# A change to a kernel

A Trainium2 kernel in Tile. Each change is traced through the code before it is run; then its result is given, and at the end why.

## The inputs

From the reference program:

~~~python
D_MODEL = 1024
BATCH = 1
SEQ = 2048
DEPTH = 1
HEAD_DIM = 64
N_HEADS_TOTAL = D_MODEL // HEAD_DIM
N_ATT_HEADS = N_HEADS_TOTAL // 2
N_RWKV_HEADS = N_HEADS_TOTAL - N_ATT_HEADS
ATT_WIDTH = N_ATT_HEADS * HEAD_DIM
RWKV_WIDTH = N_RWKV_HEADS * HEAD_DIM
MIX_WIDTH = ATT_WIDTH + RWKV_WIDTH
ROPE_DIM = HEAD_DIM // 4
ROPE_THETA = 500000.0
DILATED_PATTERNS = ((128, 1), (512, 4), (2048, 16))
SEQ_ALIGN = functools.reduce(math.lcm, [w for w, _ in DILATED_PATTERNS])
DECAY_LORA = 64
AAA_LORA = 64
GATE_LORA = 128
ATT_COLS = 3 * ATT_WIDTH
SHIFT_COLS = 3 * RWKV_WIDTH + DECAY_LORA + AAA_LORA + GATE_LORA
IN_COLS = ATT_COLS + SHIFT_COLS
FFN_HIDDEN = -(-8 * D_MODEL // (3 * 256)) * 256
ALPHA = (2.0 * DEPTH) ** 0.25
BETA = (8.0 * DEPTH) ** -0.25
LN_EPS = 1e-5
GN_EPS = 64e-5
L2_EPS = 1e-6
DECAY_SCALE = math.exp(-0.5)
kernel_name = 'hymba_dilated_attn_rwkv7_deepnorm'
~~~

The reference program's inputs, by name, type and shape:

~~~text
x: float32 [1, 2048, 1024]
positions: int32 [1, 2048]
w_in: float32 [1, 1024, 3328]
w_out: float32 [1, 1024, 1024]
mu_shift: float32 [1, 1792]
w0: float32 [1, 512]
w_decay_up: float32 [1, 64, 512]
a0: float32 [1, 512]
w_aaa_up: float32 [1, 64, 512]
w_gate_up: float32 [1, 128, 512]
k_k: float32 [1, 512]
k_a: float32 [1, 512]
r_k: float32 [1, 8, 64]
gn_g: float32 [1, 512]
gn_b: float32 [1, 512]
ln_mix_g: float32 [1, 1024]
ln_mix_b: float32 [1, 1024]
w_ffn_gate: float32 [1, 1024, 2816]
w_ffn_up: float32 [1, 1024, 2816]
w_ffn_down: float32 [1, 2816, 1024]
ln_ffn_g: float32 [1, 1024]
ln_ffn_b: float32 [1, 1024]
~~~

## The kernel

This version passes the check below. Parts that the changes do not touch are left out, as marked.

~~~python
import math
from contextlib import ExitStack
import numpy as np
import concourse.bass as bass
import concourse.tile as tile
from concourse import mybir
F32 = mybir.dt.float32
F32R = mybir.dt.float32r
I32 = mybir.dt.int32
U32 = mybir.dt.uint32
AF = mybir.ActivationFunctionType
ALU = mybir.AluOpType
AX = mybir.AxisListType
PSUM = bass.MemoryType.PSUM
DRAM = bass.MemoryType.DRAM
T = 2048
D = 1024
NQ = 4
UT = 256
NU = T // UT
NCU = UT // 128
QT = 512
KT = D // 128
AW = 512
# ... lines 25 to 28 left out
NH = FH // 128
WK, WB, WR, WN, IO = 2, 3, 4, 1, 4
FREE0, FREE1 = 14, 96
ALPHA = 2.0 ** 0.25
# ... lines 33 to 38 left out
_IN = [
    ("x", (1, T, D)), ("positions", (1, T)), ("w_in", (1, D, 3328)), ("w_out", (1, D, D)),
    ("mu_shift", (1, RWC)), ("w0", (1, 512)), ("w_decay_up", (1, 64, 512)), ("a0", (1, 512)),
    ("w_aaa_up", (1, 64, 512)), ("w_gate_up", (1, 128, 512)), ("k_k", (1, 512)), ("k_a", (1, 512)),
    ("r_k", (1, 8, 64)), ("gn_g", (1, 512)), ("gn_b", (1, 512)), ("ln_mix_g", (1, D)),
# ... lines 44 to 50 stand in the diff
    _CO[_n] = (_o, _o + _w)
    _o += _w
CWID = _o
def _constants():
    p = np.arange(128)
    c = np.zeros((128, CWID), np.float32)
    def put(name, a):
        lo, hi = _CO[name]
        c[:, lo:lo + a.shape[1]] = a
    put("ident", np.eye(128))
    s, t1 = p[:, None], np.arange(129)[None, :] - 1
    put("tri", ((s > 63) & (s <= t1)).astype(np.float32) - ((s > t1) & (s <= 63)).astype(np.float32))
    q, k = p[:, None], p[None, :]
# ... lines 64 to 71 stand in the diff
    put("invf", np.repeat(invf, 16)[:, None])
    put("sel", (k // 64 == p[:, None]))
    m = np.concatenate([(k > q), (k >= q), (k >= q)], 1).astype(np.uint32)
    return c, m
def _arrays(inputs):
    arrays = {}
    for name, shape in _IN:
        a = np.asarray(inputs[name])
        assert a.shape == shape, name
        arrays[name] = a
    c, m = _constants()
    h = np.arange(8)[:, None] * 64
    part = [(h + np.arange(a, b)).ravel() for a, b in ((0, 8), (8, 16), (16, 32), (32, 48), (48, 64))]
    order = np.concatenate(part)
    arrays.update(x_t=arrays["x"][0].T, cst=c, msk=m.reshape(128, -1),
                  w_qk=arrays["w_in"][0][:, np.concatenate([order, AW + order])])
    return {n: np.ascontiguousarray(a) for n, a in arrays.items()}
FAST = True
NPE = 1
SPLIT = [((0, 1), (0, 1)), ((2, 3), (0, 1))]
class Layer:
    def __init__(self, tc, io):
        self.tc, self.nc, self.io = tc, tc.nc, io
        self.ctx = ExitStack()
        nc = self.nc
        dr = self.ctx.enter_context(tc.tile_pool(name="scratch", bufs=1, space=DRAM))
# ... lines 98 to 107 left out
        nc.sync.dma_start(self.c, io["cst"])
        self.ident = self.cst("ident")
    def cst(self, name):
        lo, hi = _CO[name]
        return self.c[:, lo:hi]
    def split(self, src, hi, lo, h_eng="act", l_eng="dve"):
        nc = self.nc
        if h_eng == "act":
            nc.scalar.copy(hi, src)
        elif h_eng == "pool":
            nc.gpsimd.tensor_copy(hi, src)
        else:
            nc.vector.tensor_copy(hi, src)
        e = nc.vector if l_eng == "dve" else nc.gpsimd
        e.tensor_tensor(lo, src, hi.bitcast(F32), op=ALU.subtract)
    def rope_tables(self):
        nc, tc = self.nc, self.tc
        with tc.tile_pool(name="rope", bufs=1) as p:
# ... lines 126 to 128 left out
            pos = self.io["positions"]
# ... lines 130 to 132 left out
            nc.vector.tensor_scalar(ang, ang, self.cst("invf"), None, op0=ALU.mult)
            parts, rest = [], TWO_PI
            for _ in range(3):
                e = math.floor(math.log2(rest)) - 6
                v = math.floor(rest / 2.0 ** e) * 2.0 ** e
                parts.append(v)
                rest -= v
            parts.append(rest)
# ... lines 141 to 164 left out
            def put(i, o):
                nc.sync.dma_start(self.cs_d[i].rearrange("f (g j) -> (f g) j", j=128), o)
# ... lines 167 to 173 left out
    def recurrent(self):
        nc, tc, io = self.nc, self.tc, self.io
        C = 128
        tri, e2 = self.cst("tri")[:, 0:129], self.cst("e2")
        with ExitStack() as es:
            def pool(name, bufs, **kw):
                return es.enter_context(tc.tile_pool(name=name, bufs=bufs, **kw))
# ... lines 181 to 188 left out
            rp = pool("rraw", 3)
            sm = pool("rsmall", 3)
            k1 = pool("rk1", 1)
# ... lines 192 to 194 left out
            cm = es.enter_context(tc.tile_pool(name="rcm", bufs=2, space=PSUM))
# ... lines 196 to 206 left out
            def rotate(y, Q, out):
                for a in range(4):
                    c0 = Q * QT + a * 128
# ... lines 210 to 230 left out
            def group(Q, kind, g):
                cols_ = slice(Q * QT, (Q + 1) * QT)
                w, c0 = {"r": (w_in, RW0 + g * 128), "v": (w_in, 2 * AW + g * 128),
# ... lines 234 to 236 left out
                for k0 in range(0, KT, WK):
                    wh = wp.tile([128, WK, 128], F32R, name="wrh", bufs=WB)
                    wl = wp.tile([128, WK, 128], F32R, name="wrl", bufs=WB)
                    raw = wp.tile([128, WK, 128], F32, name="wraw", bufs=WR)
                    nc.sync.dma_start(raw, w[128 * k0:128 * (k0 + WK), c0:c0 + 128].rearrange("(k p) c -> p k c", p=128))
                    self.split(raw, wh, wl, "act", "pool")
                    for i in range(WK):
# ... lines 244 to 247 left out
                        for a in range(WN):
                            p = slice(a * QT // WN, (a + 1) * QT // WN)
                            nc.tensor.matmul(y[:, p], wh[:, i], h[:, p], start=k == 0 and a == 0, stop=False)
                            nc.tensor.matmul(y[:, p], wh[:, i], l[:, p], start=False, stop=False)
                            nc.tensor.matmul(y[:, p], wl[:, i], h[:, p], start=False, stop=k == KT - 1 and a == WN - 1)
                if kind in "qk":
                    src = y
                    if g == 0:
                        yc = rp.tile([128, QT], F32, name="yc", bufs=1)
                        nc.scalar.copy(yc, y)
                        src = rp.tile([128, QT], F32, name="yq", tag="io", bufs=IO)
                        rotate(yc, Q, src)
                    h = rp.tile([128, QT], F32R, name="qh", tag="io", bufs=IO)
                    l = rp.tile([128, QT], F32R, name="ql", tag="io", bufs=IO)
                    if kind == "q":
                        nc.scalar.activation(h, src, AF.Copy, scale=-0.125)
                        nc.vector.scalar_tensor_tensor(l, src, -0.125, h.bitcast(F32), op0=ALU.mult, op1=ALU.subtract)
                        dsts = (self.q_d[:, 0:64], h), (self.q_d[:, 64:128], l)
                    else:
                        self.split(src, h, l)
# ... lines 268 to 274 left out
                else:
                    ys = rp.tile([128, QT], F32, name="ys", tag="io", bufs=IO)
                    nc.scalar.copy(ys, y)
                    if kind == "r":
                        nc.sync.dma_start(self.y_d[g * 128:(g + 1) * 128, 1 + Q * QT:1 + (Q + 1) * QT], ys)
                    else:
                        pool, tag = (mm, "mm") if at_[0] > FREE1 else (yp, "y")
                        t = pool.tile([128, 4, 128], F32, name="vt", tag=tag)
                        for a in range(4):
                            nc.tensor.transpose(t[:, a], ys[:, a * 128:(a + 1) * 128], self.ident)
                        vs = rp.tile([128, 4, 128], F32, name="vs", tag="io", bufs=IO)
                        nc.scalar.copy(vs, t)
                        nc.sync.dma_start(self.v_d[cols_, g * 128:g * 128 + 128].rearrange("(a p) c -> p a c", p=128), vs)
            def cols(name, n):
                t = k1.tile([128, n], F32, name="p_" + name)
                nc.sync.dma_start(t, io[name].rearrange("o (g p) -> p (o g)", p=128) if name != "r_k"
                                  else io[name].rearrange("o (g a) c -> (a c) (o g)", a=2))
                return t
            sel = self.cst("sel")[0:2]
            HC = 8 * NCU
            GA = k2.tile([128, HC, 128], F32, name="GA")
            TN = k2.tile([128, HC, 64], F32, name="TN")
            TT_ = [(k2, k1)[i].tile([128, HC, 128], F32, name=f"TT{i}") for i in range(2)]
            GS = [k1.tile([128, 3, 128], F32, name=f"gs{i}") for i in range(8)]
            S = {hp: k1.tile([128, 128], F32, name=f"S{hp}") for hp in range(4)}
            tw = k1.tile([65, UT], F32, name="tw")
            prevfac = {}
            gsn = [0]
            def mixed(g, Q, out):
                raw = rp.tile([128, UT + 1], F32, name="raw")
                nc.sync.dma_start(raw, self.y_d[g * 128:(g + 1) * 128, Q * UT:(Q + 1) * UT + 1])
                nc.scalar.mul(out, raw[:, 1:], mu1[:, g:g + 1])
                nc.vector.scalar_tensor_tensor(out, raw[:, 0:UT], mu[:, g:g + 1], out, op0=ALU.mult, op1=ALU.add)
                return out
            def tmp(name, n=UT):
                return tp.tile([128, UT + NCU], F32, name=name, tag="t")[:, 0:n]
            def transposes(src):
                t = mm.tile([128, NCU, 128], F32, name="tr", tag="mm")
                for c in range(NCU):
                    nc.tensor.transpose(t[:, c], src[:, c * C:(c + 1) * C], self.ident)
                return t
            def prep(Q):
                u = dict(at=[], rt=[], bt=[], kt=[], fac=[])
                zl = mixed(12, Q, gp.tile([128, UT], F32, name="zl"))
                nc.scalar.activation(tw[0:64], zl[0:64], AF.Tanh)
                zg = mixed(13, Q, tmp("zg"))
                sg = gp.tile([128, UT], F32, name="sg", bufs=3)
                nc.scalar.activation(sg, zg, AF.Tanh, scale=0.5)
# ... lines 323 to 325 left out
                u["bs"] = bs = sm.tile([128, NCU, 8], F32, name="bs")
                th = []
                for c in range(NCU):
# ... lines 329 to 331 left out
                    nc.scalar.activation(t, pw, AF.Tanh, scale=0.5)
                    nc.gpsimd.tensor_scalar(t, t, 1.0, 1.0, op0=ALU.mult, op1=ALU.add)
                    th.append(t)
# ... lines 335 to 337 left out
            def pair(Q, hp, zl, th, u):
                pc = slice(hp * 128, hp * 128 + 128)
                one = slice(hp, hp + 1)
# ... lines 341 to 343 left out
                nc.scalar.copy(u["vn"][:, :, pc], transposes(zv))
                sq = tmp("sq")
                nc.scalar.activation(sq, zk, AF.Square, scale=kk_[:, one])
                pq = mm.tile([128, NCU, 2], F32, name="pq", tag="mm")
                for c in range(NCU):
                    nc.tensor.matmul(pq[:, c], sq[:, c * C:(c + 1) * C], e2, start=True, stop=True)
                nq = sm.tile([128, NCU, 2], F32, name="nq")
                nc.vector.tensor_scalar(nq, pq, L2_EPS * L2_EPS, None, op0=ALU.max)
                rn = sm.tile([128, NCU, 2], F32, name="rn")
                nc.gpsimd.tensor_tensor(rn, nq, mexp[:, 0:2 * NCU].rearrange("p (a b) -> p a b", a=NCU), op=ALU.pow)
                pr = mm.tile([2, NCU, 128], F32, name="pr", tag="mm")
                for c in range(NCU):
                    nc.tensor.transpose(pr[:, c], rn[:, c], self.ident)
                rr = sm.tile([2, UT], F32, name="rr", bufs=2)
                nc.scalar.copy(rr, pr.rearrange("p a b -> p (a b)"))
                pb = mm.tile([128, UT], F32, name="pb", tag="mm")
                nc.tensor.matmul(pb, sel, rr, start=True, stop=True)
                P = tmp("P", 129 * NCU).rearrange("p (a b) -> p a b", a=NCU)
                Pi = tmp("Pi", 129 * NCU).rearrange("p (a b) -> p a b", a=NCU)
                pl = mm.tile([128, 2, 256], F32, name="pl", tag="mm")
                for c in range(NCU):
                    nc.tensor.matmul(pl[:, c, 0:129], th[c][:, pc], tri, start=True, stop=True)
                nc.scalar.activation(P, pl[:, :, 0:129], AF.Exp, scale=-0.5 * DSC)
                nc.scalar.activation(Pi, pl[:, :, 0:129], AF.Exp, scale=0.5 * DSC)
                pa = mm.tile([128, UT], F32, name="pa", tag="mm")
                nc.tensor.matmul(pa, wa[64:128, pc], zl[64:128], start=True, stop=True)
                ta = tmp("ta")
                nc.scalar.activation(ta, pa, AF.Tanh, bias=a0h[:, one], scale=0.5)
# ... lines 372 to 378 left out
                at = up.tile([128, UT], F32, name="at")
                nc.vector.tensor_tensor(v4(at), v4(kk), P[:, :, 0:128], op=ALU.mult)
                rt = up.tile([128, UT], F32, name="rt")
# ... lines 382 to 384 left out
                bt = up.tile([128, UT], F32, name="bt")
                nc.vector.scalar_tensor_tensor(v4(bt), v4(b1), -0.5, Pi[:, :, 1:129], op0=ALU.mult, op1=ALU.mult)
                kt = up.tile([128, UT], F32, name="kt")
# ... lines 388 to 391 left out
                for c in range(NCU):
                    nc.tensor.matmul(ps[:, c], rk[:, c * C:(c + 1) * C], e2, start=True, stop=True)
                nc.vector.tensor_copy(u["bs"][:, :, 2 * hp:2 * hp + 2], ps)
                fac = sm.tile([128, NCU], F32, name="fac", bufs=12)
                last = sm.tile([128, 1], F32, name="last", bufs=10)
# ... lines 397 to 403 left out
                for n, t in (("at", at), ("rt", rt), ("bt", bt), ("kt", kt), ("fac", fac)):
                    u[n].append(t)
            def invert_blocks(Q, u):
                TT = TT_[Q % 2]
                for hp in range(4):
                    for h in range(2):
                        rows = slice(64 * h, 64 * h + 64)
# ... lines 411 to 418 left out
                for b in range(4):
                    rows = slice(32 * b, 32 * b + 32)
# ... lines 421 to 438 left out
                for b in range(4):
                    rows = slice(32 * b, 32 * b + 32)
                    nc.sync.dma_start(TT[rows, :, rows], nd[1, :, b].rearrange("x c t -> c x t"))
                return nd
            def invert_merge(Q, nd):
                TT = TT_[Q % 2]
                for b in range(3):
                    rows = slice(32 * b, 32 * b + 32)
# ... lines 447 to 450 left out
                X = cm.tile([128, HC, 32], F32, name="X", tag="cm")
# ... lines 452 to 468 left out
                for q in range(HC // 8):
                    X = cm.tile([128, 8, 64], F32, name="X6", tag="cm")
# ... lines 471 to 479 left out
            def chunk_products(Q, c, hp, u):
# ... lines 481 to 488 left out
                for h in range(2):
                    rows = slice(64 * h, 64 * h + 64)
# ... lines 491 to 512 left out
                            nc.tensor.matmul(R[:, 2 * i:2 * i + 2].rearrange("p a b -> p (a b)"), u["at"][hp][:, cs], S[hp],
                                             start=True, stop=False)
# ... lines 515 to 660 left out
    def attention(self):
        nc, tc, io = self.nc, self.tc, self.io
        amask = self.cst("amask")
        with ExitStack() as es:
            def pool(name, bufs):
                return es.enter_context(tc.tile_pool(reuse_waits="tile", name=name, bufs=bufs))
            qk0 = pool("qk0", 2)
            sp = pool("sp2", 5)
            vp = pool("vp", 2)
            tp_ = pool("tp2", 6)
            mp = pool("mp", 2)
# ... lines 672 to 677 left out
            ps_c = es.enter_context(tc.tile_pool(reuse_waits="tile", name="ps_c", bufs=1, space=PSUM))
            def blocks(p):
                out = []
                for j in range(16):
                    if p == 0:
                        out.append((slice(128 * j, 128 * j + 128), slice(128 * max(j - 1, 0), 128 * j + 128), j > 0))
                    elif p == 1:
                        r, n = j // 4, j % 4
                        end = min(512 * (n + 1) + r, T)
                        out.append((slice(512 * n + r, end, 4), slice(512 * max(n - 1, 0) + r, end, 4), n > 0))
                    else:
                        out.append((slice(j, T, 16), slice(j, T, 16), False))
                return out
            def pair_loads(hp):
                Qs, Kh, Kl = [], [], []
                qk = (qk0, qk1)[hp % 2]
                for h in (2 * hp, 2 * hp + 1):
# ... lines 695 to 698 left out
                    for half in range(2):
                        rows = slice(half * 64, half * 64 + 64)
                        nc.sync.dma_start(a[rows].bitcast(F32), self.kh_d[h])
                        nc.sync.dma_start(b[rows].bitcast(F32), self.kl_d[h])
                    Qs.append(q)
                    Kh.append(a)
                    Kl.append(b)
                return Qs, Kh, Kl
            def load_v(hp, p):
                v = vp.tile([128, 16, 128], F32, name="v")
                cols = slice(hp * 128, hp * 128 + 128)
                if p == 0:
                    nc.sync.dma_start(v, self.v_d[:, cols].rearrange("(n j) c -> j n c", j=128))
                elif p == 1:
                    src = self.v_d[:, cols].rearrange("(n i r) c -> r i n c", i=128, r=4)
                    for r in range(4):
                        nc.sync.dma_start(v[:, 4 * r:4 * r + 4], src[r])
# ... lines 716 to 722 stand in the diff
                per = 4 if p == 2 else 2
                w = 128 if p == 2 else 256
                bl = blocks(p)
                probs = {}
                def scores(j0):
                    for h in range(2):
                        s = ps_s.tile([128, per, w], F32, name="s")
                        e = sp.tile([128, per, w], F32, name="e")
                        for i in range(per):
                            j = j0 + i
                            qsl, ksl, prev = bl[j]
                            c0 = 0 if (prev or p == 2) else 128
                            nc.tensor.matmul(s[:, i, c0:], Qs[h][:, qsl], Kh[h][:, ksl], start=True, stop=False)
# ... lines 736 to 744 stand in the diff
                    for h in range(2):
                        t = ps_t.tile([128, 4, 128], F32, name="t")
                        used = []
                        for b in range(per):
                            kb = b0 + b
                            todo = [(kb, 128 if p != 2 else 0, 2 * b if p != 2 else b)]
                            if p != 2 and kb + 1 < 16 and bl[kb + 1][2]:
                                todo.append((kb + 1, 0, 2 * b + 1))
                            for j, c, slot in todo:
                                e, i = probs[h, j]
                                nc.tensor.transpose(t[:, slot], e[:, i, c:c + 128], self.ident)
                                used.append(slot)
                        n = max(used) + 1
                        ts = tp_.tile([128, 4, 128], F32, name="ts")
                        if h == 0:
                            nc.scalar.copy(ts[:, :n], t[:, :n])
                        else:
                            nc.vector.tensor_copy(ts[:, :n], t[:, :n])
                        out.append(ts)
                    return out
                def gather(J, pT):
                    acc = ps_o.tile([128, 4, 128], F32, name="acc")
                    q0 = 4 * J
                    def mm(kb, slot, n, qs, start, stop):
                        for h in range(2):
                            rows = slice(64 * h, 64 * h + 64)
                            nc.tensor.matmul(acc[rows, qs:qs + n], v[:, kb, rows], pT[kb // per][h][:, slot:slot + n],
# ... lines 772 to 802 left out
                else:
                    scores(0)
                    for i in range(8):
                        if i < 7:
                            scores(2 * i + 2)
                        pT[i] = transposed(2 * i)
# ... lines 809 to 841 stand in the diff
                nc.vector.reciprocal(ls, ls)
                nc.vector.tensor_tensor(w, w, ls[:, None, :].to_broadcast([128, 3, 32]), op=ALU.mult)
                if True:
                    ft = ps_c.tile([96, 128], F32, name="ft", tag="cv")
                    nc.tensor.transpose(ft, w.rearrange("p a b -> p (a b)"), self.ident)
                    fs = mp.tile([96, 128], F32, name="fs")
# ... lines 848 to 850 left out
                for Q in range(NQ):
                    cols = slice(Q * QT, (Q + 1) * QT)
                    us = []
                    for p in range(3):
                        u = fp.tile([128, QT], F32, name="u", bufs=3)
                        if hp < 3 or Q >= NPE:
                            f = fp.tile([128, QT], F32, name="f", bufs=6)
                            src = self.f_d[hp, p]
                            for h in range(2):
                                s = src[h:h + 1, cols]
                                nc.sync.dma_start(f[64 * h:64 * h + 64], bass.AP(tensor=s.tensor, offset=s.offset,
                                                                                 ap=[[0, 64], [1, QT]]))
                            (nc.vector if p == 2 else nc.gpsimd).tensor_tensor(u, os_[p][:, cols], f, op=ALU.mult)
                        else:
                            g = ps_s.tile([128, 4, 128], F32, name="g", tag="s")
                            for n in range(4):
                                for h in range(2):
                                    nc.tensor.matmul(g[64 * h:64 * h + 64, n], w4[:, p, h, 4 * Q + n:4 * Q + n + 1].to_broadcast([128, 64]),
                                                     self.ident, start=True, stop=True)
                            g = g.rearrange("p a b -> p (a b)")
                            if p == 0:
                                f = fp.tile([128, QT], F32, name="f", bufs=6)
                                nc.scalar.copy(f, g)
                                nc.gpsimd.tensor_tensor(u, os_[p][:, cols], f, op=ALU.mult)
                            else:
                                nc.vector.tensor_tensor(u, os_[p][:, cols], g, op=ALU.mult)
                        us.append(u)
                    if hp < 3 or Q >= NPE:
                        nc.gpsimd.tensor_tensor(us[0], us[0], us[1], op=ALU.add)
                        nc.vector.tensor_tensor(us[0], us[0], us[2], op=ALU.add)
                    else:
                        nc.vector.tensor_tensor(us[1], us[1], us[2], op=ALU.add)
                        nc.vector.tensor_tensor(us[0], us[0], us[1], op=ALU.add)
# ... lines 884 to 895 stand in the diff
        self.nc.sync.dma_start(t, bass.AP(tensor=a.tensor, offset=a.offset, ap=[[0, 128], [1, D]]))
        return t
    def norm(self, sp, t, g, b, eps, mexp, fast=False):
        nc = self.nc
        st = sp.tile([128, 2, 6], F32, name="st", bufs=4)
        for i in range(2):
            nc.vector.bn_stats(st[:, i], t[:, i * 512:(i + 1) * 512])
        mv = sp.tile([128, 2], F32, name="mv", bufs=4)
        nc.vector.bn_aggr(mv, st)
        rs = sp.tile([128, 1], F32, name="rs", bufs=4)
        nc.gpsimd.tensor_tensor(rs, mv[:, 1:2], eps, op=ALU.add)
        nc.gpsimd.tensor_tensor(rs, rs, mexp, op=ALU.pow)
        if fast:
            nc.vector.scalar_tensor_tensor(t, t, mv[:, 0:1], g, op0=ALU.subtract, op1=ALU.mult)
            nc.vector.scalar_tensor_tensor(t, t, rs, b, op0=ALU.mult, op1=ALU.add)
        else:
            nc.vector.tensor_scalar(t, t, mv[:, 0:1], rs, op0=ALU.subtract, op1=ALU.mult)
            nc.gpsimd.tensor_tensor(t, t, g, op=ALU.mult)
            nc.gpsimd.tensor_tensor(t, t, b, op=ALU.add)
    def tail(self):
        nc, tc, io = self.nc, self.tc, self.io
        with ExitStack() as es:
            def pool(name, bufs, **kw):
                return es.enter_context(tc.tile_pool(name=name, bufs=bufs, reuse_waits="tile", **kw))
            hp_ = pool("thid", 16)
            rp = pool("traw", 3)
            wp = pool("tw", 5)
            np_ = pool("tn", 8)
            c1 = pool("tc1", 1)
            sp = pool("tsm", 1)
            ip = pool("tin", 1)
            ps = pool("tps", 4, space=PSUM)
            pg = pool("tpg", 4, space=PSUM)
            rows = {}
            eps = c1.tile([128, 1], F32, name="eps")
            nc.vector.memset(eps, LN_EPS)
            mexp = c1.tile([128, 1], F32, name="mexp")
            nc.vector.memset(mexp, -0.5)
            def product(w, ks, lhs, z, alpha, groups=None, beside=iter(()), done=None):
                n = len(z)
                for tts, halves in groups or [(range(n), (0,)), (range(n), (1,))]:
                    banks = [(tt, half) for half in halves for tt in tts]
                    acc = {q: ps.tile([128, 512], F32, name="acc") if i < 4 else pg.tile([128, 512], F32, name="acc2", tag="y")
                           for i, q in enumerate(banks)}
                    for k in ks:
                        pairs = None
                        for half in halves:
                            raw = rp.tile([128, 512], F32, name="draw")
                            nc.sync.dma_start(raw, w[k * 128:(k + 1) * 128, half * 512:half * 512 + 512])
                            wh = wp.tile([128, 512], F32R, name="wh")
                            wl = wp.tile([128, 512], F32R, name="wl")
                            self.split(raw, wh, wl, "act", "dve")
                            pairs = pairs or lhs(k)
                            for tt in tts:
                                h, l = pairs[tt // 4]
                                tk = slice(tt % 4 * 128, tt % 4 * 128 + 128)
                                y = acc[tt, half]
                                nc.tensor.matmul(y, h[:, tk], wh, start=k == ks[0], stop=False)
                                nc.tensor.matmul(y, l[:, tk], wh, start=False, stop=False)
                                nc.tensor.matmul(y, h[:, tk], wl, start=False, stop=k == ks[-1])
                        next(beside, None)
                    for tt in tts:
                        for half in halves:
                            cs = slice(half * 512, half * 512 + 512)
                            if alpha:
                                nc.vector.scalar_tensor_tensor(z[tt][:, cs], z[tt][:, cs], alpha, acc[tt, half],
# ... lines 962 to 968 stand in the diff
            def residual(B):
                z = []
                for tt in range(4):
                    t = np_.tile([128, D], F32, name="z")
                    nc.sync.dma_start(t, io["x"][0, (4 * B + tt) * 128:(4 * B + tt + 1) * 128])
                    z.append(t)
                return z
            def mix(Bs, zs, ks, alpha, keep=False, beside=iter(()), groups=None, done=None):
                kept = {}
                def lhs(k):
                    if k in kept:
                        return kept[k]
                    pairs = []
                    for B in Bs:
                        raw = rp.tile([128, QT], F32, name="or", bufs=2)
                        nc.sync.dma_start(raw, self.o_d[k, :, B * QT:(B + 1) * QT])
                        if keep:
                            pair = [hp_.tile([128, QT], F32R, name="oh", tag="hid") for i in range(2)]
                        else:
                            pair = [wp.tile([128, QT], F32R, name=f"om{i}", tag=("wh", "wl")[i]) for i in range(2)]
                        self.split(raw, *pair)
                        pairs.append(pair)
# ... lines 991 to 993 left out
                product(io["w_out"][0], ks, lhs, [t for z in zs for t in z], alpha, groups, beside, done)
            def norm_mix(z, fast=False):
                for t in z:
                    self.norm(sp, t, rows["ln_mix_g"], rows["ln_mix_b"], eps, mexp, fast)
                    yield
            names = ("B11", "B21", "T2", "T3", "T1", "T4", "B22")
            def operands(z, hT):
                for n in names:
                    hT[n] = [ip.tile([128, 4, 256], F32R, name=n + i) for i in "hl"]
                for k in range(4):
                    src = {}
                    for i in range(2):
                        tp = pg.tile([128, 512], F32, name="tp", tag="y")
                        for tt in range(4):
                            c0 = (k + 4 * i) * 128
                            nc.tensor.transpose(tp[:, tt * 128:(tt + 1) * 128], z[tt][:, c0:c0 + 128], self.ident)
                        t = sp.tile([128, 512], F32, name=f"hr{i}")
                        nc.scalar.copy(t, tp)
                        src[f"B{i + 1}1"], src[f"B{i + 1}2"] = t[:, 0:256], t[:, 256:512]
                    yield
                    t = sp.tile([128, 4, 256], F32, name="T", tag="g", bufs=2)
                    for i, (n, p, q) in enumerate((("T1", "B12", "B11"), ("T2", "B22", "T1"), ("T3", "B22", "B12"), ("T4", "T2", "B21"))):
                        nc.gpsimd.tensor_tensor(t[:, i], src[p], src[q], op=ALU.subtract)
                        src[n] = t[:, i]
                    yield
                    for n in names:
                        self.split(src[n], hT[n][0][:, k], hT[n][1][:, k])
                    yield
            def up(hT, js, beside=iter(())):
                hid = [None] * NH
                for j in js[::2]:
                    g = sp.tile([128, 2, 512], F32, name="g", bufs=2)
                    for n in ("w_ffn_gate", "w_ffn_up"):
                        raws = []
                        for i in range(2):
                            raw = rp.tile([128, 4, 256], F32, name="graw")
                            nc.sync.dma_start(raw, io[n][0][i * 512:i * 512 + 512, j * 128:j * 128 + 256]
                                              .rearrange("(k p) c -> p k c", p=128))
                            raws.append(raw)
                        A = {f"A{r + 1}{c + 1}": raws[c][:, :, r * 128:r * 128 + 128] for r in range(2) for c in range(2)}
                        def comb(name, p, q, op, dst=None):
                            if dst is None:
                                dst = sp.tile([128, 4, 128], F32, name=name)
# ... lines 1037 to 1039 left out
                        comb("S2", "S1", "A11", ALU.subtract)
                        comb("S3", "A11", "A21", ALU.subtract, A["A21"])
                        comb("S4", "A12", "S2", ALU.subtract)
                        def mul(a, b):
                            wh = wp.tile([128, 4, 128], F32R, name="gh", tag="wh")
                            wl = wp.tile([128, 4, 128], F32R, name="gl", tag="wl")
                            self.split(A[a], wh, wl, "act", "dve")
                            y = pg.tile([128, 256], F32, name="y")
                            for k in range(4):
                                h, l = (t[:, k] for t in hT[b])
                                nc.tensor.matmul(y, wh[:, k], h, start=k == 0, stop=False)
                                nc.tensor.matmul(y, wh[:, k], l, start=False, stop=False)
                                nc.tensor.matmul(y, wl[:, k], h, start=False, stop=k == 3)
                            return y
                        c = g if n == "w_ffn_gate" else sp.tile([128, 2, 512], F32, name="c")
                        lo, hi = slice(0, 256), slice(256, 512)
                        p1 = sp.tile([128, 256], F32, name="p1")
                        nc.scalar.copy(p1, mul("A11", "B11"))
                        nc.vector.tensor_tensor(c[:, 0, lo], p1, mul("A12", "B21"), op=ALU.add)
                        u2 = sp.tile([128, 256], F32, name="u2")
                        nc.vector.tensor_tensor(u2, p1, mul("S2", "T2"), op=ALU.add)
                        u3 = sp.tile([128, 256], F32, name="u3")
# ... lines 1062 to 1065 left out
                        nc.vector.tensor_tensor(c[:, 1, lo], u3, mul("A22", "T4"), op=ALU.subtract)
# ... lines 1067 to 1071 left out
                    for i in range(2):
                        h = hp_.tile([128, QT], F32R, name="h", tag="hid")
                        l = hp_.tile([128, QT], F32R, name="l", tag="hid")
                        self.split(g[:, i], h, l, "act", "pool")
                        hid[j + i] = (h, l)
                    next(beside, None)
                return hid
            both = [[np_.tile([128, D], F32, name="z") for _ in range(4)] for _ in range(2)]
            mix((0, 1), both, [4, 5, 6, 7], 0.0, True)
            for n in ("ln_mix_g", "ln_mix_b", "ln_ffn_g", "ln_ffn_b"):
                rows[n] = self.row(c1, n)
            z, zn = both
            hT = {}
            for B, zs in enumerate(both):
                for tt, t in enumerate(zs):
                    for half in range(2):
                        cs = slice(half * 512, half * 512 + 512)
                        xr = sp.tile([128, 512], F32, name="xr", tag=f"hr{half}")
                        nc.sync.dma_start(xr, io["x"][0, (4 * B + tt) * 128:(4 * B + tt + 1) * 128, cs])
                        nc.vector.scalar_tensor_tensor(t[:, cs], xr, ALPHA, t[:, cs], op0=ALU.mult, op1=ALU.add)
                if B == 0:
                    mix((0,), (z,), [0, 1, 2, 3], 1.0, True, groups=SPLIT, done=norm_mix(z, True))
                else:
                    mix((1,), (zn,), [0, 1, 2, 3], 1.0, True, operands(z, hT))
            parts = [list(range(a, b)) for a, b in ((0, 8), (8, 16), (16, NH))]
            def finish(z, B, fast=False):
                for tt, t in enumerate(z):
                    self.norm(sp, t, rows["ln_ffn_g"], rows["ln_ffn_b"], eps, mexp, fast)
                    nc.sync.dma_start(io["out"][0, (4 * B + tt) * 128:(4 * B + tt + 1) * 128], t)
                    yield
            tasks = norm_mix(zn, FAST)
            for B in range(NQ):
                for p, js in enumerate(parts):
                    hid = up(hT, js, tasks)
                    groups = done = None
                    if p == 1 and 0 < B < NQ - 1:
                        zn = residual(B + 1)
                        mix((B + 1,), (zn,), list(range(KT)), ALPHA)
                        tasks = norm_mix(zn, FAST)
                    elif p == 2 and B < NQ - 1:
# ... lines 1112 to 1118 stand in the diff
                    z = zn
def body(tc, io):
    layer = Layer(tc, io)
    layer.rope_tables()
    layer.recurrent()
# ... lines 1124 to 1126 left out
def kernel(**inputs):
# ... lines 1128 to 1130 left out
    arrays, io = _arrays(inputs), {}
    for name, a in arrays.items():
        io[name] = nc.dram_tensor(name, a.shape, mybir.dt.from_np(a.dtype), kind="ExternalInput").ap()
    io["out"] = nc.dram_tensor("out", (1, T, D), F32, kind="ExternalOutput").ap()
    with tile.TileContext(nc, schedule_with_timeline_sim=True) as tc:
        body(tc, io)
    r = run_bass_kernel_spmd(nc, [arrays], core_ids=[0])
    return r.results[0]["out"]
~~~

## The check

Each version is built for the chip and then run in the instruction-level simulator with its race detector on. The run must end, and the outputs must be finite and agree with the reference within bounds. A version can fail by a data race, a semaphore race, a deadlock, NaN or inf, wrong values, a read of memory that it has not written, or a refusal by the build. The simulator fills memory that was never written with NaN and refuses most reads of bytes that still belong to an earlier tile. Tile gives a tile its slot at its first write; tiles of one tag take their slots in the order in which the code first writes them, while other ready work may be reordered; a deadlock over slots is found when the kernel is built.

## Change 1, to the kernel above

~~~diff
--- before.py
+++ after.py
@@ -44,7 +44,7 @@
     ("ln_mix_b", (1, D)), ("w_ffn_gate", (1, D, FH)), ("w_ffn_up", (1, D, FH)),
     ("w_ffn_down", (1, FH, D)), ("ln_ffn_g", (1, D)), ("ln_ffn_b", (1, D)),
 ]
-_CW = {"ident": 128, "tri": 130, "amask": 256, "d8": 8, "e16": 16, "d32": 32, "nl": 4, "e2": 2, "invf": 1, "sel": 128}
+_CW = {"ident": 128, "tri": 130, "amask": 256, "d8": 8, "e16": 16, "e4": 128, "m4": 16, "e2": 2, "invf": 1, "sel": 128}
 _CO = {}
 _o = 0
 for _n, _w in _CW.items():
@@ -64,8 +64,8 @@
     put("amask", np.concatenate([np.where(k >= q, 0.0, BIG), np.where(k <= q, 0.0, BIG)], 1))
     put("d8", (p[:, None] % 8 == np.arange(8)))
     put("e16", (p[:, None] // 8 == np.arange(16)))
-    put("d32", (p[:, None] % 32 == np.arange(32)))
-    put("nl", (p[:, None] // 32 == np.arange(4)))
+    put("e4", (p[:, None] % 32 == k // 4))
+    put("m4", (p[:, None] % 4 == np.arange(16) // 4))
     put("e2", (p[:, None] // 64 == np.arange(2)))
     half = 8
     invf = (500000.0 ** (-np.arange(half) / half)).astype(np.float32)
@@ -716,7 +716,7 @@
                 else:
                     nc.sync.dma_start(v, self.v_d[:, cols].rearrange("(i r) c -> i r c", r=16))
                 return v
-            def pattern(hp, p, ql, m, l):
+            def pattern(hp, p, ql, ml):
                 Qs, Kh, Kl = ql
                 v = load_v(hp, p)
                 o = op.tile([128, T], F32, name="o")
@@ -736,9 +736,9 @@
                             nc.tensor.matmul(s[:, i, c0:], Qs[h][:, qsl], Kl[h][:, ksl], start=False, stop=True)
                             mk = amask[:, 128:] if not prev else amask
                             nc.vector.tensor_tensor_reduce(e[:, i, c0:], s[:, i, c0:], mk, 1.0, BIG, ALU.add, ALU.min,
-                                                           m[:, p, h, j:j + 1])
-                            nc.scalar.activation(e[:, i, c0:], e[:, i, c0:], AF.Exp, bias=m[:, p, h, j:j + 1], scale=-1.0,
-                                                 accum_out=l[:, p, h, j:j + 1])
+                                                           ml[:, p, 0, h, j:j + 1])
+                            nc.scalar.activation(e[:, i, c0:], e[:, i, c0:], AF.Exp, bias=ml[:, p, 0, h, j:j + 1], scale=-1.0,
+                                                 accum_out=ml[:, p, 1, h, j:j + 1])
                             probs[h, j] = (e, i)
                 def transposed(b0):
                     out = []
@@ -809,33 +809,39 @@
                         if i % 2:
                             gather(i // 2, pT)
                 return o
-            def merge(hp, os_, m, l):
-                d8 = self.cst("d8")[:, :, None].to_broadcast([128, 8, 16])
-                d32 = self.cst("d32")[:, None, :, None].to_broadcast([128, 4, 32, 4])
-                cv = ps_c.tile([128, 2, 2, 2, 16], F32, name="cv")
-                for a, src in enumerate((m, l)):
-                    for h in range(2):
-                        w2 = mp.tile([128, 4, 32, 4], F32, name="w2", bufs=1)
-                        i2 = src[:, 1, h].rearrange("p (r n) -> p n r", r=4)[:, :, None, :].to_broadcast([128, 4, 32, 4])
-                        nc.vector.tensor_tensor(w2, i2, d32, op=ALU.mult)
-                        for n in range(4):
-                            nc.tensor.matmul(cv[:, a, 0, h, 4 * n:4 * n + 4], w2[:, n].rearrange("p a b -> p (a b)"),
-                                             self.cst("nl"), start=True, stop=True)
-                        w3 = mp.tile([128, 8, 16], F32, name="w3")
-                        nc.vector.tensor_tensor(w3, src[:, 2, h][:, None, :].to_broadcast([128, 8, 16]), d8, op=ALU.mult)
-                        nc.tensor.matmul(cv[:, a, 1, h], w3.rearrange("p a b -> p (a b)"), self.cst("e16"), start=True, stop=True)
-                ml = mp.tile([128, 2, 3, 32], F32, name="ml")
-                nc.vector.tensor_copy(ml[:, 0, 0], m[:, 0].rearrange("p h n -> p (h n)"))
-                nc.vector.tensor_copy(ml[:, 1, 0], l[:, 0].rearrange("p h n -> p (h n)"))
-                nc.vector.tensor_copy(ml[:, :, 1:3], cv.rearrange("p a b h n -> p a b (h n)"))
+            def merge(hp, os_, stats):
+                a4 = stats.rearrange("p a b h n -> p a (b h) n")
+                cv = ps_c.tile([128, 320], F32, name="cv")
+                c1 = cv[:, 0:256].rearrange("p (q a n) -> p q a n", q=4, a=4)
+                for q in range(4):
+                    rows = slice(32 * q, 32 * q + 32)
+                    nc.tensor.matmul(c1[:, q].rearrange("p a n -> p (a n)"), self.cst("e4")[rows],
+                                     a4[rows, 1].rearrange("p a n -> p (a n)"), start=True, stop=True, tile_position=(32 * q, 0))
+                w3 = mp.tile([128, 4, 8, 16], F32, name="w3", bufs=1)
+                nc.vector.tensor_tensor(w3, a4[:, 2, :, None].to_broadcast([128, 4, 8, 16]),
+                                        self.cst("d8")[:, None, :, None].to_broadcast([128, 4, 8, 16]), op=ALU.mult)
+                for i in range(4):
+                    nc.tensor.matmul(cv[:, 256 + 16 * i:272 + 16 * i], w3[:, i].rearrange("p a b -> p (a b)"), self.cst("e16"),
+                                     start=True, stop=True)
+                w2 = mp.tile([128, 16, 16], F32, name="w2", bufs=1)
+                nc.vector.tensor_tensor(w2, cv[:, 0:256].rearrange("p (g n) -> p g n", g=16),
+                                        self.cst("m4")[:, None, :].to_broadcast([128, 16, 16]), op=ALU.mult)
+                wr = mp.tile([128, 4, 4, 4], F32, name="wr")
+                nc.vector.tensor_reduce(wr.rearrange("p q a n -> p (q a) n"), w2.rearrange("p g (r n) -> p g n r", r=4),
+                                        axis=AX.X, op=ALU.add)
+                ml = mp.tile([128, 3, 4, 16], F32, name="mln")
+                nc.vector.tensor_copy(ml[:, 0], a4[:, 0])
+                nc.vector.tensor_copy(ml[:, 1].rearrange("p a (n q) -> p a n q", q=4), wr.rearrange("p q a n -> p a n q"))
+                nc.vector.tensor_copy(ml[:, 2].rearrange("p a n -> p (a n)"), cv[:, 256:320])
+                ml = ml.rearrange("p a (b h) n -> p a b (h n)", b=2)
                 mx = mp.tile([128, 32], F32, name="mx")
-                nc.vector.tensor_tensor(mx, ml[:, 0, 0], ml[:, 0, 1], op=ALU.min)
-                nc.vector.tensor_tensor(mx, mx, ml[:, 0, 2], op=ALU.min)
+                nc.vector.tensor_tensor(mx, ml[:, 0, 0], ml[:, 1, 0], op=ALU.min)
+                nc.vector.tensor_tensor(mx, mx, ml[:, 2, 0], op=ALU.min)
                 w = mp.tile([128, 3, 32], F32, name="w")
-                nc.vector.tensor_tensor(w, mx[:, None, :].to_broadcast([128, 3, 32]), ml[:, 0], op=ALU.subtract)
+                nc.vector.tensor_tensor(w, mx[:, None, :].to_broadcast([128, 3, 32]), ml[:, :, 0], op=ALU.subtract)
                 nc.scalar.activation(w, w, AF.Exp)
                 wl = mp.tile([128, 3, 32], F32, name="wl")
-                nc.vector.tensor_tensor(wl, w, ml[:, 1], op=ALU.mult)
+                nc.vector.tensor_tensor(wl, w, ml[:, :, 1], op=ALU.mult)
                 ls = mp.tile([128, 32], F32, name="ls")
                 nc.vector.tensor_tensor(ls, wl[:, 0], wl[:, 1], op=ALU.add)
                 nc.vector.tensor_tensor(ls, ls, wl[:, 2], op=ALU.add)
@@ -884,12 +890,11 @@
                     nc.sync.dma_start(self.o_d[hp, :, cols], us[0])
             for hp in range(4):
                 ql = pair_loads(hp)
-                m = mp.tile([128, 3, 2, 16], F32, name="m")
-                l = mp.tile([128, 3, 2, 16], F32, name="l")
+                ml = mp.tile([128, 3, 2, 2, 16], F32, name="ml")
                 os_ = []
                 for p in range(3):
-                    os_.append(pattern(hp, p, ql, m, l))
-                merge(hp, os_, m, l)
+                    os_.append(pattern(hp, p, ql, ml))
+                merge(hp, os_, ml)
     def row(self, pool, n):
         t = pool.tile([128, D], F32, name="b_" + n)
         a = self.io[n]
@@ -962,7 +967,7 @@
                                                                op0=ALU.mult, op1=ALU.add)
                             else:
                                 nc.scalar.copy(z[tt][:, cs], acc[tt, half])
-                        if done:
+                        if done and halves[-1]:
                             next(done)
                 for _ in beside:
                     pass
@@ -1112,7 +1117,7 @@
                         hT = {}
                         tasks = operands(zn, hT)
                     elif p == 2:
-                        groups, done = [((0, 1, 2), (0, 1)), ((3,), (0, 1))], finish(z, B, True)
+                        groups, done = [((0, 1, 2), (0, 1)), ((3,), (0,)), ((3,), (1,))], finish(z, B, True)
                     product(io["w_ffn_down"][0], js, lambda k: hid[k:k + 1], z, 1.0 if p else ALPHA, groups, tasks, done)
                 if B < NQ - 1:
                     tasks = finish(z, B, FAST)
~~~

### Trace

1. The hunks, in order.
- `_CW`: `d32` (32 columns) and `nl` (4) give way to `e4` (128) and `m4` (16); the constant tile grows by 108 fp32 columns.
- `put("e4", p % 32 == k // 4)`, shape [128, 128]; `put("m4", p % 4 == arange(16) // 4)`, shape [128, 16].
- `pattern` takes one tile `ml` in place of `m` and `l`.
- `scores`: the minimum goes to `ml[:, p, 0, h, j]`, the sum to `ml[:, p, 1, h, j]`.
- `merge`: `cv` becomes [128, 320] in `ps_c` (bufs=1, tag `cv`); four matmuls with `tile_position=(32 * q, 0)`; new tiles `w3`, `w2`, `wr`, `mln` in `mp`.
- The `hp` loop allocates `ml` as [128, 3, 2, 2, 16], tag `ml`, bufs 2.
- `product`: `next(done)` runs only when `halves[-1]` is nonzero.
- The last down product: group `((3,), (0, 1))` splits into `((3,), (0,))` and `((3,), (1,))`.

2. Is `ml` written in full before `merge` reads it? `pattern` runs for p = 0, 1, 2, and the printed loop, the one for p == 0, calls `scores(0)`, then `scores(2 * i + 2)` for i = 0..6, so j covers 0..15 with h = 0, 1. The p == 1 and p == 2 branches are left out; the diff does not alter their calls. That gives 3 × 2 × 2 × 16 = 192 columns, the whole tile. The inner tile is named `mln`, so it does not share the tag `ml` with `stats`, which it copies from. Closed by `name="mln"`.

3. Do the values of pattern 1 land in token order? In `blocks(1)`, block j = 4r + n, and partition i holds token 512n + r + 4i. The target is block N = 4n + q at partition p', token 128N + p'. So i = 32q + p'//4 and r = p' % 4.
- Matmul q gives `c1[p', q, a, j]` = sum over the 32 rows of `e4[32q + s, p']` × `a4[32q + s, 1, a, j]`. `e4` is 1 where s == p'//4, so the value comes from partition 32q + p'//4.
- `m4[p', j]` keeps j // 4 == p' % 4, which is r. The reduce over `r` in `"p g (r n) -> p g n r"` leaves `wr[p', q, a, n]`.
- The copy into `"p a (n q) -> p a n q"` sets index 4n + q = N. For p' = 5, q = 2, n = 3: source partition 65, j = 7, token 1536 + 1 + 260 = 1797 = 128 × 14 + 5. The arithmetic agrees.

4. Pattern 2: block j, partition i holds token j + 16i. `w3[i, a, d, j]` is nonzero for d == i % 8. The matmul with `e16` selects i // 8 == N, and output partition 16d + j holds token j + 16(8N + d) = 128N + 16d + j. Columns 256..271 for i = 0, up to 304..319 for i = 3, match `cv[:, 256:320]` read as (a n). The final view `"p a (b h) n -> p a b (h n)"` puts the minimum at b = 0 and the sum at b = 1, as `mx`, `w` and `wl` index them. No mismatch here.

5. Bank size and written-bits of `cv`. 320 × 4 = 1280 bytes, inside one 2048-byte bank. Each of the eight matmuls has `start=True, stop=True` and its own columns. The Trainium skill, "PSUM — Partial Sum Buffer", states that a first matmul clears bits over the bank but leaves the data; nothing accumulates here, so earlier columns survive. All 320 columns are written on 128 partitions before the Vector reads. Operands are legal: both matmul inputs are fp32 SBUF, and `w2` has a single PSUM input.

6. Can the four `c1` matmuls collide in the bank? Run by hand:
- q = 0: operands on partitions 0..31, tile (0, 0), output partitions 0..127, bytes 0..255.
- q = 1: partitions 32..63, tile (32, 0), bytes 256..511.
- q = 2: tile (64, 0), bytes 512..767.
- q = 3: partitions 96..127, tile (96, 0), bytes 768..1023.

Each has K = 32, M = 128, N = 64. The tile position equals the operands' start partition, so that rule holds. The four are four different row tiles, and all write every quadrant of the one bank of `cv`. They are consecutive in the code, and all their inputs (`e4`, `stats`) are ready together, so nothing stands between them on TensorE except queue order. The columns are disjoint, so no read-after-write or write-after-write on bytes links q to q + 1.

7. Is queue order enough for these four? The Trainium skill, "TensorE: Matmul & The Clock Gate", states that matmuls start and end in program order, but that matmuls in distinct row groups run concurrently, starting a few nanoseconds apart. A 64-column fp32 matmul lasts far longer than that offset, so q = 0 still writes while q = 1 begins. The PSUM page cited in step 5 warns that different row tiles may not access one bank at the same time, that software must synchronize them, and that the collision error was measured from 4 fp32 columns per matmul upward; here there are 64. Tile serializes same-bank pairs of two different engines, but gives two TensorE instructions queue order only. No printed line adds a wait or gives each q its own PSUM tile. The removed code used full 128-row matmuls into `cv` (`w2[:, n]` with `nl`), which were not row-tiled. The finding is a PSUM bank conflict, first at hp = 0 between q = 0 and q = 1.

8. Tags and space in `merge`. `ft` shares tag `cv` with bufs=1. The readers of `cv` are the `w2` product and the copy into `ml[:, 2]`; neither depends on `ft`, so the slot frees and no cycle forms. The tag stays at one bank. In SBUF `w3` grows to 2048 bytes, `w2` shrinks from 2048 to 1024, the constants grow by 432 bytes; the pool totals are left out and no sum is formed.

9. `next(done)` counts in `product`. With `SPLIT`, both groups have `halves[-1]` = 1, giving 2 + 2 = 4 calls for the 4 yields of `norm_mix`. For the last block: group 1 calls three times (tt = 0, 1, 2), group `((3,), (0,))` has `halves[-1]` = 0 and calls none, group `((3,), (1,))` calls once. `finish` normalizes z[3] only after both halves were added. Each new group opens one `acc` with `start=k == ks[0]` over js = 16..21. Four calls meet four yields.

10. Weighing. Steps 2 to 5, 8 and 9 find the indexing, the values, the slots and the tail sound. The one fault is that of steps 6 and 7: four row-tiled matmuls write the same bank and quadrants of `cv` with only TensorE queue order between them, in every `merge`, starting at hp = 0. It does not depend on data and comes before the tail. A refusal at build over the same pattern, or over unseen SBUF totals, is possible but no printed line shows it. The forecast is a data race in the form of a PSUM bank conflict.

Verdict before the run: it fails with a data race (chance of passing: 17 in 100).

### Result

The version failed with a data race.

~~~text
PsumBankConflict: PSUM bank conflict (core 0): PE WRITE(cv_15044) and the earlier PE WRITE(cv_15044) both use PSUM bank 7, partitions 0-31, and nothing orders them: the earlier instruction is PE instruction #5785 and engine PE is only synchronized with PE instructions through #5772. PSUM collision: two Tensor Engine matmuls from different row tiles (stationary operands at SBUF partitions 0 and 32, tiling mode 32x128) write the same PSUM bank quadrant (partitions 0-127 and 0-127) without ordering. The PE array runs different row tiles of one tiling mode concurrently; on trn2 this is NRT error 1004 (PSUM_COLLISION) at 4 or more fp32 columns per matmul and silently wrong sums at 1-2 columns.
Prior Instruction I-15045 :  PE Matmult out=[dt.float32@cv_15044_set:[[320, 128], [1, 64]]] in=[dt.float32@ml_14171_set+64:[[192, 32], [1, 64]], dt.float32@c_68_set+538:[[813, 32], [1, 128]]] start_tensor_calc=True stop_tensor_calc=True tile_size=(32, 128) tile_position=(0, 0) 
Current Instruction I-15046 :  PE Matmult out=[dt.float32@cv_15044_set+64:[[320, 128], [1, 64]]] in=[dt.float32@ml_14171_set+6208:[[192, 32], [1, 64]], dt.float32@c_68_set+26554:[[813, 32], [1, 128]]] start_tensor_calc=True stop_tensor_calc=True tile_size=(32, 128) tile_position=(32, 0) 
~~~

## Trying a fix

Steps 6 and 7 found this. I-15045 and I-15046 are the q = 0 and q = 1 matmuls, at `tile_position` (0, 0) and (32, 0), into `cv_15044` in bank 7. A repair must remove the row tiles: one full-height matmul does so without more banks.

~~~diff
--- before.py
+++ after.py
@@ -813,9 +813,10 @@
                 a4 = stats.rearrange("p a b h n -> p a (b h) n")
                 cv = ps_c.tile([128, 320], F32, name="cv")
-                c1 = cv[:, 0:256].rearrange("p (q a n) -> p q a n", q=4, a=4)
+                w1 = mp.tile([128, 4, 4, 16], F32, name="w1", tag="w2", bufs=1)
+                nc.vector.memset(w1, 0.0)
                 for q in range(4):
                     rows = slice(32 * q, 32 * q + 32)
-                    nc.tensor.matmul(c1[:, q].rearrange("p a n -> p (a n)"), self.cst("e4")[rows],
-                                     a4[rows, 1].rearrange("p a n -> p (a n)"), start=True, stop=True, tile_position=(32 * q, 0))
+                    nc.vector.tensor_copy(w1[rows, q], a4[rows, 1])
+                nc.tensor.matmul(cv[:, 0:256], self.cst("e4"), w1.rearrange("p q a n -> p (q a n)"), start=True, stop=True)
                 w3 = mp.tile([128, 4, 8, 16], F32, name="w3", bufs=1)
                 nc.vector.tensor_tensor(w3, a4[:, 2, :, None].to_broadcast([128, 4, 8, 16]),
~~~

With `w1` zero outside row block q, `e4` over 128 rows still picks only partition 32q + p'//4, so the 256 columns keep their values and no row tile is left in `merge`. `w1` takes 1024 bytes, as `w2` does, in the one slot of tag `w2`; the product into `w2` already waits for this matmul, so no cycle forms. The remaining risk is a second fault in the merge values or the new tail, which the early stop hid. Chance of passing: 87 in 100.

The patched version passed the check.

The run confirms that with one 128-row matmul into `cv[:, 0:256]` the message is gone and the values hold within the bounds; the patched version was not run on a chip. The patch cures the fault. The sentence above that a repair must remove the row tiles is too strict: row tiles that write different banks, or that are ordered by a wait, would also meet the rule. The patch gives up the four short row-tiled matmuls and adds a memset and four copies per `merge`. Sharing tag `w2` makes the next `merge`'s `w1` wait for this one's reduce over `w2`. The printed code shows no other place to mend.

## Why change 1 failed

The deciding rule comes from the Trainium skill, "PSUM — Partial Sum Buffer": different row tiles of one tiling mode may not write the same quadrant of one bank at once, and software must order them, disjoint columns or not. The removed code was safe because its matmuls into `cv` used all 128 rows. The fault would matter on a chip too (not run): that page reports error 1004 from 4 fp32 columns per matmul, and these write 64.

The trace in hindsight. The forecast before the run of change 1 was right. Steps 6 and 7 decided it and hold, with q = 0 and q = 1 as the pair; that it came at hp = 0 is likely, not named. Step 2 rested on the left-out p == 1 and p == 2 branches, and step 8 formed no sum over the left-out pool totals. The run settles step 10's doubt: the build accepted the kernel. The patched version passed with the tail of step 9 unchanged, so the check found no second fault behind the first.

To carry over. When a change adds matmuls from different row tiles, whether `tile_position` is written or follows from the start partitions of the operands, check which PSUM bank and quadrants each one writes: disjoint columns of one tile can still be one bank, and TensorE queue order does not separate row tiles.
